# A change to a kernel

A Trainium2 kernel in Tile for eight cores. Each change is traced through the code before it is run; then its result is given, and at the end why.

## The inputs

From the reference program:

~~~python
D_MODEL = 2048
BATCH = 1
SEQ = 512
DEPTH = 1
GRID_W = 64
ROPE_THETA = 10000.0
Q_BLOCK = 128
RMS_EPS = 1e-6
MLA_HEADS = 8
MLA_Q_RANK = 512
MLA_KV_RANK = 256
MLA_NOPE_DIM = 128
MLA_ROPE_DIM = 64
MLA_V_DIM = 128
GQA_HEADS = 8
GQA_KV_HEADS = 2
GQA_HEAD_DIM = 128
GQA_GROUP = GQA_HEADS // GQA_KV_HEADS
N_EXPERTS = 16
EC_CAPACITY = 2
EXPERT_FF = 1024
IN_WIDTHS = (
    MLA_Q_RANK,
    MLA_KV_RANK,
    MLA_ROPE_DIM,
    GQA_HEADS * GQA_HEAD_DIM,
    GQA_KV_HEADS * GQA_HEAD_DIM,
    GQA_KV_HEADS * GQA_HEAD_DIM,
    D_MODEL,
    D_MODEL,
)
IN_COLS = sum(IN_WIDTHS)
IN_SPLITS = tuple(int(s) for s in np.cumsum(IN_WIDTHS)[:-1])
kernel_name = "hybrid_mla_gqa_axial_ec_moe_encoder"
_drawn_inputs = setup_float32
def setup_float32(seed: int = 0) -> dict:
    key = jax.random.key(0)
    ks = jax.random.split(key, 24)
    f32 = jnp.float32
    L = DEPTH
    def w(k, shape, fan_in):
        return jax.random.normal(k, shape, f32) * (fan_in ** -0.5)
    def gain(k, shape):
        return 1.0 + 0.02 * jax.random.normal(k, shape, f32)
    return {
        "x": jax.random.normal(ks[0], (BATCH, SEQ, D_MODEL), f32),
        "c": jax.random.normal(ks[1], (BATCH, D_MODEL), f32),
        "w_ada": w(ks[2], (L, D_MODEL, 6 * D_MODEL), D_MODEL),
        "b_ada": 0.02 * jax.random.normal(ks[3], (L, 6 * D_MODEL), f32),
        "g_mix": gain(ks[4], (L, D_MODEL)),
        "w_in": w(ks[5], (L, D_MODEL, IN_COLS), D_MODEL),
        "g_cq": gain(ks[6], (L, MLA_Q_RANK)),
        "g_ckv": gain(ks[7], (L, MLA_KV_RANK)),
        "w_uq": w(ks[8], (L, MLA_Q_RANK, MLA_HEADS * (MLA_NOPE_DIM + MLA_ROPE_DIM)), MLA_Q_RANK),
        "w_ukv": w(ks[9], (L, MLA_KV_RANK, MLA_HEADS * (MLA_NOPE_DIM + MLA_V_DIM)), MLA_KV_RANK),
        "g_qn": gain(ks[10], (L, GQA_HEAD_DIM)),
        "g_kn": gain(ks[11], (L, GQA_HEAD_DIM)),
        "w_br_a": w(ks[12], (L, MLA_HEADS * MLA_V_DIM, D_MODEL), MLA_HEADS * MLA_V_DIM),
        "w_br_b": w(ks[13], (L, GQA_HEADS * GQA_HEAD_DIM, D_MODEL), GQA_HEADS * GQA_HEAD_DIM),
        "w_out": w(ks[14], (L, D_MODEL, D_MODEL), D_MODEL),
        "g_ffn": gain(ks[15], (L, D_MODEL)),
        "w_router": w(ks[16], (L, D_MODEL, N_EXPERTS), D_MODEL),
        "w_e_gate": w(ks[17], (L, N_EXPERTS, D_MODEL, EXPERT_FF), D_MODEL),
        "w_e_up": w(ks[18], (L, N_EXPERTS, D_MODEL, EXPERT_FF), D_MODEL),
        "w_e_down": w(ks[19], (L, N_EXPERTS, EXPERT_FF, D_MODEL), EXPERT_FF),
        "g_final": gain(ks[20], (D_MODEL,)),
    }
def setup_float32(seed=0):
    import zlib
    import numpy as np
    out = dict(_drawn_inputs(seed))
    spreads = {}
    factors = {'g_mix': 6.085,
     'g_cq': 8.0,
     'g_ckv': 8.0,
     'g_qn': 8.0,
     'g_kn': 7.905,
     'g_ffn': 2.917,
     'g_final': 2.875}
    for name, (base, spread) in spreads.items():
        noise = np.random.default_rng([zlib.crc32(name.encode()), seed]).standard_normal(out[name].shape)
        drawn = base * np.exp(spread * noise) if base else spread * noise
        out[name] = __import__('jax').numpy.asarray(drawn.astype(out[name].dtype))
    for name, factor in factors.items():
        out[name] = (out[name] * factor).astype(out[name].dtype)
    return out
def setup_inputs():
    return {k: jnp.asarray(v).astype(jnp.bfloat16) for k, v in setup_float32(0).items()}
~~~

## The kernel

This version passes the check below. Parts that the changes do not touch are left out, as marked.

~~~python
import numpy as np
import concourse.bass as bass
from concourse.libnrt import PhysicalAddress, get_dma_mask_from_physical, logical_to_physical_core_id
from concourse import mybir
BF = mybir.dt.bfloat16
F16 = mybir.dt.float16
F32 = mybir.dt.float32
AF = mybir.ActivationFunctionType
OP = mybir.AluOpType
AX = mybir.AxisListType
EIGHT = ("core_a", "core_b", "hbm")
GROUPS = [list(range(8))]
EPS = 1e-6
def input_shard_spec():
    return {
        "g_cq": (None, EIGHT),
        "g_ckv": (None, EIGHT),
        "w_e_gate": (None, EIGHT, None, None),
        "w_e_up": (None, EIGHT, None, None),
        "w_e_down": (None, EIGHT, None, None),
    }
def _tables():
    t = np.arange(512)
    f = (10000.0 ** (-np.arange(32, dtype=np.float32) / 32)).astype(np.float32)
    def ang(pos):
        return pos.astype(np.float32)[:, None] * f[None, :]
    a1, ar, ac = ang(t), ang(t // 64), ang(t % 64)
    tab = np.stack(
        [np.cos(ar), np.cos(ac), np.sin(ar), np.sin(ac), np.cos(a1), np.sin(a1)], 1
    )
    return np.ascontiguousarray(
        tab.reshape(4, 128, 192).transpose(1, 0, 2).astype(np.float32)
    )
def _consts():
    i = np.arange(128)
    pair = np.zeros((128, 128), np.float32)
    pair[i, i] = 1
    pair[i, (i + 64) % 128] = 1
    tri = (i[None, :] > i[:, None]).astype(np.float32)
    iota = np.tile(np.arange(64, dtype=np.float32)[None], (128, 1))
    ind = np.zeros((128, 2), np.float32)
    ind[0:64, 0] = 1
    ind[64:96, 1] = 1
    return np.concatenate([pair, tri, iota, ind], 1)
def kernel(tc, ins, outs):
    nc = tc.nc
    out = outs[0][0]
    pid = nc.sync.partition_id()
    vpid = nc.vector.partition_id()
    tabs_d = nc.inline_tensor(_tables(), name="rope_tabs")
# ... lines 51 to 54 left out
    with es:
# ... lines 56 to 59 left out
        def ps(dtype=F32, tag="ps"):
            return pp.tile(
                [128, 512 if dtype == F32 else 1024], dtype, tag=tag, bufs=6 if tag == "ps" else 2, name=tag
            )
        uid = [0]
        def wt(shape, dtype, tag=None, bufs=1):
            uid[0] += 1
            nm = f"{tag or 't'}_{uid[0]}"
            return cpool.tile(shape, dtype, tag=tag or nm, bufs=bufs, name=nm)
        def at(kb, shape, dtype):
            uid[0] += 1
            nm = f"ar{kb}_{uid[0]}".replace(".", "p")
            return arena.tile(shape, dtype, tag=nm, bufs=1, name=nm, offset=int(kb * 1024))
        def act(o, i, func=AF.Copy, **kw):
            return nc.scalar.activation(o, i, func, **kw)
        def vts(o, i, s1, op0, s2=None, op1=None, eng=None, **kw):
            e = eng or nc.vector
            if op1 is None:
                return e.tensor_scalar(o, i, s1, None, op0, **kw)
            return e.tensor_scalar(o, i, s1, s2, op0, op1, **kw)
        def vtt(o, a, b, op, eng=None):
            return (eng or nc.vector).tensor_tensor(o, a, b, op)
        def vstt(o, a, s, b, op0, op1, **kw):
            return nc.vector.scalar_tensor_tensor(o, a, s, b, op0, op1, **kw)
        mm = nc.tensor.matmul
        tr = nc.tensor.transpose
        chain = []
        SYNC = mybir.DependencyInfo(
            mybir.DependencyClass.Sync, mybir.DependencyReason.DATA
        )
        def nbytes(ap):
            n = 2
            for d in ap.shape:
                n *= d
            return n
        def wload(o, i, k=1250000, free=False, after=None):
            d = nc.sync.dma_start(out=o, in_=i)
            n = nbytes(o)
            if after is not None:
                tc.add_manual_dep(d.ins, after.ins.name, SYNC, reason="order")
            if not free:
                left = k - n
                for p, m in reversed(chain):
                    left -= m
                    if left < 0:
                        tc.add_manual_dep(d.ins, p.ins.name, SYNC, reason="throttle")
                        break
            chain.append((d, n))
            return d
        def group(dsts):
            return tc.collective(replica_groups=GROUPS, shared_outs=[d[:] for d in dsts], sems=len(dsts))
        pend = {}
        def send(cc, j, pairs, **kw):
            inc = 0
            for d, s in pairs:
                inc += cc.remote_dma_broadcast_einops(d, s, remote_sem=cc.sems[j], **kw)
            pend.setdefault(id(cc), []).append((j, inc, [d for d, _ in pairs]))
        def settle(cc):
            for j, inc, ds in pend.pop(id(cc)):
                cc.wait_inc(cc.sems[j], inc, acquire=ds)
        AG = dict(repeat="R p f -> S p R f")
        def rstd_pow(o, ss, scale):
            vts(o, ss, scale, OP.mult, EPS, OP.add)
            nc.gpsimd.tensor_tensor(o, o, mhalf[:, 0 : o.shape[1]], OP.pow)
        idn = wt([128, 128], F32)
        mhalf = wt([128, 16], F32)
        nc.gpsimd.memset(mhalf[:], -0.5)
        xbf = at(0, [128, 4, 2048], BF)
        xr = ins["x"][0].rearrange("(t p) c -> t p c", p=128)
        rows = wt([128, 128], BF)
        for a, b, nm in ((0, 16, "c"), (16, 112, "b_ada"), (112, 128, "g_mix")):
            nc.sync.dma_start(out=rows[a:b], in_=ins[nm][0].rearrange("(t p) -> t p", p=128))
        nc.sync.dma_start(out=idn[:], in_=idn_d[:, :])
        for t in range(4):
            wload(xbf[:, t], xr[t], free=True)
        wada1 = at(16, [128, 16, 2, 256], BF)
        wadar = ins["w_ada"][0].rearrange("(t p) c -> p t c", p=128)
        for kk in range(4):
            for j in range(2):
                wload(
                    wada1[:, kk * 4 : kk * 4 + 4, j],
                    wadar[:, kk * 4 : kk * 4 + 4, bass.ds(pid * 256 + j * 2048, 256)],
                    free=True,
                )
        gqk = wt([128, 2, 128], BF)
        wload(gqk[:, 0], ins["g_qn"].broadcast_to([128, 128]), free=True)
        wload(gqk[:, 1], ins["g_kn"].broadcast_to([128, 128]), free=True)
        gA = wt([96, 1], BF)
        wload(gA[0:64], ins["g_cq"].rearrange("a b -> b a"), free=True)
        wload(gA[64:96], ins["g_ckv"].rearrange("a b -> b a"), free=True)
        wz = at(160, [128, 16, 264], BF)
        wv = at(168.25, [128, 16, 128], BF)
        winr = ins["w_in"][0].rearrange("(t p) c -> p t c", p=128)
        kvh = pid // 4
        for kk in range(1):
# ... lines 155 to 160 left out
        wrt = wt([128, 16, 16], BF)
        wload(wrt[:], ins["w_router"][0].rearrange("(t p) e -> p t e", p=128), free=True)
        wrt_own = wt([128, 2, 16], BF)
        wload(
            wrt_own[:],
            ins["w_router"][0][bass.ds(pid * 256, 256), :].rearrange("(t p) e -> p t e", p=128),
            free=True,
        )
        gffn_own = wt([128, 2], BF)
        wload(
            gffn_own[:],
            ins["g_ffn"][:, bass.ds(pid * 256, 256)].rearrange("a (t p) -> p (a t)", p=128),
            free=True,
        )
        xown = wt([128, 4, 256], BF)
        wload(xown[:], ins["x"][0][:, bass.ds(pid * 256, 256)].rearrange("(t p) c -> p t c", p=128), free=True)
        tabs = at(176, [128, 4, 6, 32], F32)
        wload(tabs[:].rearrange("p t a f -> p t (a f)"), tabs_d[:, :, :])
        cst = wt([128, 322], F32)
        wload(cst[:], cst_d[:, :], free=True)
        pairt, tri, iota, ind = cst[:, 0:128], cst[:, 128:256], cst[:, 256:320], cst[0:96, 320:322]
        wzero = at(190, [128, 512], BF)
        nc.gpsimd.memset(wzero[:], 0.0)
        pw = ps(tag="pg")
        for _ in range(16):
            mm(pw[:], lhsT=wzero[:, 0:128], rhs=wzero[:], start=True, stop=True)
        es_s = ExitStack()
        es_s.enter_context(
# ... lines 189 to 195 left out
        def stat_a(t):
            act(jk[:, 0:1536], xbf[:, t, 0:1536], AF.Square, accum_out=ssx[:, t, 0:1])
            vstt(jk[:, 1536:2048], xbf[:, t, 1536:2048], 1.0, xbf[:, t, 1536:2048], OP.mult, OP.mult, accum_out=ssx[:, t, 1:2])
        def stat_b(t):
            r = rstdx[:, t : t + 1]
            vtt(r, ssx[:, t, 0:1], ssx[:, t, 1:2], OP.add)
            rstd_pow(r, r, 1.0 / 2048)
        def stat_c(t):
            r = rstdx[:, t : t + 1]
            dgh = at(186 + t * 0.5, [128, 128], BF)
            dgl = at(186.25 + t * 0.5, [128, 128], BF)
            vts(dgh[:], idn[:], r, OP.mult)
            vstt(dgl[:], idn[:], r, dgh[:], OP.mult, OP.subtract)
            diag[t] = (dgh, dgl)
        rowsf = at(192, [128, 128], F32)
        nc.vector.tensor_copy(rowsf[:], rows[:])
        p0 = ps()
        tr(p0[:, 0:128], rowsf[:], idn[:])
        cols = wt([128, 128], F32)
        th = wt([128, 16], F32)
# ... lines 216 to 220 left out
        stat_b(0)
        vstt(scf[:], th[:], 1.0, cols[:, 0:16], OP.add, OP.mult)
        vts(scf[:], scf[:], 0.5, OP.mult)
        nc.vector.tensor_copy(sc2[:, :, 0], scf[:])
        vtt(sc2[:, :, 1], scf[:], sc2[:, :, 0], OP.subtract)
        b3 = cols[:].rearrange("p (s t) -> p s t", t=16)
        idh = wt([128, 128], F16)
        nc.vector.tensor_copy(idh[:], idn[:])
        mown = wt([128, 4], F32)
        pm = ps(tag="pg")
        def mod1(kk):
            for j in range(2):
                for ct in range(2):
                    o = (j * 2 + ct) * 8 + kk * 2
                    for k in range(kk * 4, kk * 4 + 4):
                        mm(
                            pm[:, o : o + 2],
                            lhsT=wada1[:, k, j, ct * 128 : (ct + 1) * 128],
                            rhs=sc2[:, k],
                            start=k == kk * 4,
                            stop=k == kk * 4 + 3,
                        )
# ... lines 243 to 280 left out
        def modcols(w, o, tag="ps"):
            p = ps(tag=tag)
            for ct in range(2):
                for k in range(16):
                    mm(
                        p[:, ct * 2 : ct * 2 + 2],
                        lhsT=w(k, ct),
                        rhs=sc2[:, k],
                        start=k == 0,
                        stop=k == 15,
                    )
            return nc.vector.tensor_reduce(o, p[:, 0:4].rearrange("p (c h) -> p c h", h=2), AX.X, OP.add)
        mall = wt([128, 8, 4], F32)
        with group([mall]) as cc:
            mod1(3)
            mod_last = nc.vector.tensor_reduce(mown[:], pm[:, 0:32].rearrange("p (j h) -> p j h", h=8), AX.X, OP.add)
            send(cc, 0, [(mall[:], mown[:])], **AG)
            settle(cc)
# ... lines 299 to 308 left out
        for s in range(4):
            wload(
                wuq[:, s],
                ins["w_uq"][0].rearrange("(R s p) c -> s R p c", R=8, s=4)[s][
                    :, :, bass.ds(pid * 192, 192)
                ],
            )
        for s in range(2):
            wload(
                wukv[:, s],
                ins["w_ukv"][0].rearrange("(R s p) c -> s R p c", R=8, s=2)[s][
                    :, :, bass.ds(pid * 256, 256)
                ],
# ... lines 322 to 333 left out
        for _ in range(8):
            mm(pw[:], lhsT=wzero[:, 0:128], rhs=wzero[:], start=True, stop=True)
        shc = wt([128, 16], F32)
        ac = wt([128, 16], F32)
        mv = mall[:].rearrange("p r (j c) -> p j r c", j=2)
        vtt(shc[:].rearrange("p (r c) -> p r c", c=2), mv[:, 0], b3[:, 1].rearrange("p (r c) -> p r c", c=2), OP.add)
        vtt(ac[:].rearrange("p (r c) -> p r c", c=2), mv[:, 1], b3[:, 2].rearrange("p (r c) -> p r c", c=2), OP.add)
        vstt(ac[:], ac[:], 1.0, b3[:, 7], OP.add, OP.mult)
        gneg = at(175, [128, 2, 128], F32)
        vts(gneg[:], gqk[:], -1.0, OP.mult, eng=nc.gpsimd)
        T1 = [at(182 + 2 * j, [128, 4, 128], F32) for j in range(2)]
        T2 = [at(186 + 2 * j, [128, 4, 128], F32) for j in range(2)]
        for j in range(2):
            for h in range(2):
                v = lambda a: a.rearrange("p t (a h f) -> p t a h f", a=2, h=2)[:, :, :, h]
                g = lambda a, hh: a[:, j].rearrange("p (a h f) -> p a h f", a=2, h=2)[:, :, hh].unsqueeze(1).broadcast_to([128, 4, 2, 32])
                vtt(v(T1[j][:]), tabs[:, :, 0:2], g(gqk, h), OP.mult, eng=nc.gpsimd)
                vtt(v(T2[j][:]), tabs[:, :, 2:4], g(gneg if h == 0 else gqk, 1 - h), OP.mult, eng=nc.gpsimd)
        cqT = at(0, [128, 4, 1024], F16)
        ckvT = at(8, [128, 2, 1024], F16)
# ... lines 354 to 358 left out
        gAf = wt([96, 1], F32)
        nc.gpsimd.tensor_copy(gAf[:], gA[:])
        lp = ps()
        zp = [ps() for _ in range(4)]
        for k in range(16):
            act(hhi[:, k], xnT[:, k], AF.Identity, scale=ac[:, k : k + 1], bias=shc[:, k : k + 1])
            hf = at(190 + 2 * (k % 2), [128, 512], F32)
            vts(hf[:], xnT[:, k], ac[:, k : k + 1], OP.mult, shc[:, k : k + 1], OP.add)
            vtt(hlo[:, k], hf[:], hhi[:, k], OP.subtract)
            for i, h in enumerate((hhi, hlo)):
# ... lines 369 to 393 left out
        def gate(m):
            p = ps(tag="pg")
            for k in range(16):
                mm(p[:], lhsT=wgt[m // 2][:, k, (m % 2) * 128 : (m % 2 + 1) * 128], rhs=hhi[:, k], start=k == 0, stop=k == 15)
                if k % 4 == 3 and k < 15:
                    yield
            act(sg[:, m], p[:], AF.Tanh, scale=0.5)
            yield
# ... lines 402 to 416 left out
        def modrest():
            for j in range(4):
                modcols(lambda k, ct: wada2[:, j, k, ct * 128 : (ct + 1) * 128], mc[:, j], tag="pg")
                yield
        xT = wt([128, 2, 512], BF)
        def xtr():
            for c in range(2):
                p = ps(tag="pg")
                for t in range(4):
                    mm(p[:, t * 128 : (t + 1) * 128], lhsT=xown[:, t, c * 128 : (c + 1) * 128], rhs=idh[:], start=True, stop=True)
                act(xT[:, c], p[:])
                yield
        def chain_of(*gens):
            for g in gens:
                yield from g
        filler = chain_of(vproj(), gate(0), gate(1), modrest(), xtr(), gate(2), gate(3))
        def fill(n):
            for _ in range(n):
                if next(filler, 0) is None:
                    continue
        fill(2)
        pss = ps()
        for t in range(4):
            mm(pss[:, t * 2 : t * 2 + 2], lhsT=sq[:, t * 128 : (t + 1) * 128], rhs=ind, start=True, stop=True)
        kk_last = nc.vector.tensor_copy(kko[:, :, 40:42], pss[:, 0:8].rearrange("p (t c) -> p t c", c=2))
        am = amine[:].rearrange("p a b -> p (a b)")
# ... lines 443 to 450 left out
        for j, nm in enumerate(("w_br_a", "w_br_b")):
            wload(
                wbr[:, 1 - j],
                ins[("w_br_b", "w_br_a")[j]][0].rearrange("(t p) c -> p t c", p=128)[
                    :, :, bass.ds(pid * 256, 256)
                ],
                after=kk_last,
            )
        for kk in range(2):
            s = slice(kk * 8, kk * 8 + 8)
            wload(
                wout[:, s],
                ins["w_out"][0].rearrange("(t p) c -> p t c", p=128)[
                    :, s, bass.ds(pid * 256, 256)
                ],
            )
        GU = []
        pre = {}
        def gu_load(e, hf, after=None):
            for nm in ("w_e_gate", "w_e_up"):
                r = ins[nm][0, e].rearrange("(t p) c -> p t c", p=128)
                ws = []
                for i in range(2):
# ... lines 474 to 483 left out
        DN = []
        DSLOT = [160, 168, 128, 136, 0, 8, 16, 24]
        def dn_load(c):
            for e in range(2):
                r = ins["w_e_down"][0, e].rearrange("(t p) (h j c) -> p t h j c", p=128, h=2, j=4)
                w = at(DSLOT[len(DN)], [128, 8, 2, 256], BF)
                for h in range(2):
                    wload(w[:, :, h], r[:, :, h, c])
                DN.append(w)
        def halves(z, h):
            return z.rearrange("p (x h f) -> p x h f", h=2, f=32)[:, :, h]
        def rope_big(j, rows_scale=None):
            rt2 = at(190, [128, 512], F32)
            tmq = at(192, [128, 512], F32)
            z = qk[j][:].rearrange("p t f -> p (t f)")
            t2 = T2[j][:].rearrange("p t f -> p (t f)")
            for h in range(2):
                vtt(halves(rt2[:], h), halves(z, 1 - h), halves(t2, h), OP.mult, eng=nc.gpsimd)
            vtt(tmq[:], z, T1[j][:].rearrange("p t f -> p (t f)"), OP.mult)
            vtt(z, tmq[:], rt2[:], OP.add)
        def sumsq(j, o):
            jq = at(192, [128, 4, 128], F32)
            act(jq[:].rearrange("p t f -> p (t f)"), qk[j][:].rearrange("p t f -> p (t f)"), AF.Square)
            nc.vector.tensor_reduce(o, jq[:], AX.X, OP.add)
        SPL = dict(qh=112, kh=114, qnh=116, knh=118, qrh=120, krh=122)
        def split(src, n, name):
            d = at(SPL[name], [n, 2, 512], F16)
            act(d[:, 0], src[0:n, :])
            vtt(d[:, 1], src[0:n, :], d[:, 0], OP.subtract)
            return d
        def rope64(z, name, o):
# ... lines 515 to 518 left out
            for h in range(2):
                vtt(zr[:].rearrange("p t (h f) -> p t h f", h=2)[:, :, h], zv[:, :, h], cos, OP.mult)
                vtt(zt[:].rearrange("p t (h f) -> p t h f", h=2)[:, :, h], zv[:, :, 1 - h], sin, OP.mult, eng=nc.gpsimd)
            for h in range(2):
                o = zr[:].rearrange("p t (h f) -> p t h f", h=2)[:, :, h]
                vtt(o, o, zt[:].rearrange("p t (h f) -> p t h f", h=2)[:, :, h], OP.add if h else OP.subtract)
            p = ps()
            for t in range(4):
                tr(p[0:64, t * 128 : (t + 1) * 128], zr[:, t], idn[:])
            return split(p, 64, name)
        rqk = wt([128, 2, 4], F32)
        sumsq(0, rqk[:, 0])
        rope_big(0)
        rstd_pow(rqk[:, 0], rqk[:, 0], 1.0 / 128)
        cq4 = cqT[:].rearrange("p s (l f) -> p s l f", l=2)
        ck4 = ckvT[:].rearrange("p s (l f) -> p s l f", l=2)
# ... lines 535 to 574 left out
        for t in range(4):
            tr(qT[:, t * 128 : (t + 1) * 128], qk[0][:, t], idn[:])
        qh = split(qT, 128, "qh")
        fill(8)
# ... lines 579 to 589 left out
        rope_big(1)
        rstd_pow(rqk[:, 1], rqk[:, 1], 1.0 / 128)
        vtt(qk[1][:], qk[1][:], rqk[:, 1].unsqueeze(2).broadcast_to([128, 4, 128]), OP.mult)
        sst = wt([128, 8], F32)
        ksv = kall[:].rearrange("p r (t c) -> p t c r", c=42)
        nc.vector.tensor_reduce(sst[:].rearrange("p (t c) -> p t c", c=2), ksv[:, :, 40:42], AX.X, OP.add)
        rc = wt([128, 2, 4], F32)
        sv = sst[:].rearrange("p (t c) -> p c t", c=2)
        for j, n in enumerate((512, 256)):
            vts(rc[:, j], sv[:, j], 1.0 / n, OP.mult, EPS, OP.add)
        rcf = rc[:].rearrange("p a b -> p (a b)")
        nc.gpsimd.tensor_tensor(rcf, rcf, mhalf[:, 0:8], OP.pow)
        scq = wt([128, 4], F32)
        vts(scq[:], rqk[:, 0], 128 ** -0.5, OP.mult)
        scm = wt([128, 4], F32)
        vts(scm[:], rc[:, 0], 192 ** -0.5, OP.mult)
        for t in range(4):
            act(va[:, t], vap[:, t * 128 : (t + 1) * 128], AF.Copy, scale=rc[:, 1, t : t + 1])
        rrow = ps()
        for t in range(4):
            mm(rrow[:, t * 128 : (t + 1) * 128], lhsT=rc[:, 1, t : t + 1].broadcast_to([128, 128]), rhs=idn[:], start=True, stop=True)
        rrs = at(190, [128, 512], F32)
        act(rrs[:], rrow[:])
# ... lines 613 to 620 left out
        for t in range(4):
            tr(kT[:, t * 128 : (t + 1) * 128], qk[1][:, t], idn[:])
        kh = split(kT, 128, "kh")
        PTs = [at(182, [128, 4, 512], F16), at(124, [128, 4, 512], F16)]
# ... lines 625 to 634 left out
        def scores(hd, t):
            pairs, scale = heads[hd][0:2]
            S = ps()
# ... lines 638 to 646 left out
            nm = wt([128, 1], F32, tag="nm", bufs=4)
            vts(nm[:], mx[:], scale[:, t : t + 1], OP.mult, -1.0, OP.mult)
            pe = at((157, 158, 159, 193)[(hd * 4 + t) % 4], [128, 512], F16)
            sm = wt([128, 1], F32, tag="sm", bufs=4)
            act(pe[:], S[:], AF.Exp, scale=scale[:, t : t + 1], bias=nm[:], accum_out=sm[:])
            rs = wt([128, 1], F32, tag="rs", bufs=4)
            nc.vector.reciprocal(rs[:], sm[:])
            dg = wt([128, 128], F16, tag="dg", bufs=4)
            vts(dg[:], idh[:], rs[:], OP.mult)
            return pe, dg
        def ptrans(hd, t, pe, dg):
            pt = ps()
            for k in range(4):
                mm(pt[:, k * 128 : (k + 1) * 128], lhsT=pe[:, k * 128 : (k + 1) * 128], rhs=dg[:], start=True, stop=True)
            dst = PTs[hd][:, :, t * 128 : (t + 1) * 128]
            s = pt[:].rearrange("p (k q) -> p k q", k=4)
            if t % 2:
                act(dst, s)
            else:
                nc.vector.tensor_copy(dst, s)
        def finish_head(hd):
            _, _, v, oT, oall = heads[hd]
            o = ps()
            for k in range(4):
                mm(o[:], lhsT=v[:, k], rhs=PTs[hd][:, k], start=k == 0, stop=k == 3)
            act(oT[:], o[:])
            send(att, hd, [(oall[:], oT[:])], **AG)
        units = [(hd, t) for hd in range(2) for t in range(4)]
        queue = []
        def drain():
            u, r = queue.pop(0)
            ptrans(*u, *r)
            if u[1] == 3:
                finish_head(u[0])
        for u in units:
            queue.append((u, scores(*u)))
            if u[0] == 1:
                fill(1)
            if len(queue) > 2:
                drain()
        fill(1)
        drain()
        fill(1)
        drain()
        settle(att)
        es_att.close()
        fill(100)
        gu_load(1, 0)
        es_m = ExitStack()
        mall2 = [at(112 + 8 * m, [128, 8, 512], F16) for m in range(2)]
        m24a = wt([128, 8, 4], F32)
        mrg = es_m.enter_context(group([*mall2, m24a]))
        for j, sx in enumerate((3, 4, 5, 6)):
            vtt(mc[:, j], mc[:, j], b3[:, sx, bass.ds(vpid * 2, 2)], OP.add)
        m24 = wt([128, 2, 2], F32)
        nc.vector.tensor_copy(m24[:, 0], mc[:, 1])
        nc.vector.tensor_copy(m24[:, 1], mc[:, 3])
        rv2 = wt([128, 2, 2], F32)
        vts(rv2[:, 0], mc[:, 0], 0.5, OP.mult)
        vstt(rv2[:, 1], mc[:, 2], 1.0, gffn_own[:], OP.add, OP.mult)
        send(mrg, 2, [(m24a[:], m24[:].rearrange("p a b -> p (a b)"))], **AG)
        sh2 = wt([128, 16], F32)
        gt2c = wt([128, 16], F32)
        es_v = ExitStack()
        es_v.enter_context(tc.manual_schedule(engines={mybir.EngineType.PE, mybir.EngineType.DVE}))
        wrf = at(184, [128, 16, 16], F32)
        nc.vector.tensor_copy(wrf[:], wrt[:])
        wrf_own = wt([128, 2, 16], F32)
        nc.vector.tensor_copy(wrf_own[:], wrt_own[:])
        vtt(wrf_own[:], wrf_own[:], rv2[:, 1].unsqueeze(2).broadcast_to([128, 2, 16]), OP.mult)
        oneb = wt([128, 1], BF)
        nc.vector.memset(oneb[:], 1.0)
        srs = wt([128, 4], F32)
        vts(srs[:], rstdx[:], 1.0, OP.min)
        pab = [[ps(), ps()] for _ in range(2)]
        for br, oall in ((0, oaall), (1, oball)):
            for m in range(2):
                for R in range(8):
                    mm(pab[br][m][:], lhsT=wbr[:, br, R, m * 128 : (m + 1) * 128], rhs=oall[:, R], start=R == 0, stop=R == 7)
        pre[96] = at(96, [128, 8, 512], BF)
        for u in range(2):
            wload(
                pre[96][:, u * 4 : u * 4 + 4],
                ins["w_e_gate"][0, 1].rearrange("(t p) c -> p t c", p=128)[:, u * 4 : u * 4 + 4, 512:1024],
            )
        for m in range(2):
            t1 = at(176, [128, 512], F32)
            vstt(t1[:], sg[:, m], 1.0, pab[0][m][:], OP.add, OP.mult)
            t2 = at(178, [128, 512], F32)
            vstt(t2[:], sg[:, 2 + m], 1.0, pab[1][m][:], OP.add, OP.mult)
            mo = at(180 + m, [128, 512], F16)
            vtt(mo[:], t1[:], t2[:], OP.add)
            send(mrg, m, [(mall2[m][:], mo[:])], **AG)
        settle(mrg)
        es_m.close()
        nc.vector.tensor_copy(sh2[:].rearrange("p (r c) -> p r c", c=2), m24a[:, :, 0:2])
        nc.vector.tensor_copy(gt2c[:].rearrange("p (r c) -> p r c", c=2), m24a[:, :, 2:4])
        p = ps()
        for k in range(16):
            mm(p[0:16, 0:1], lhsT=wrf[:, k], rhs=sh2[:, k : k + 1], start=k == 0, stop=k == 15)
        shc16 = wt([16, 1], F32)
        act(shc16[:], p[0:16, 0:1])
        p = ps()
        mm(p[:, 0:16], lhsT=shc16[:].broadcast_to([16, 128]), rhs=idn[0:16, 0:16], start=True, stop=True)
        shr = wt([128, 16], F32)
        act(shr[:], p[:, 0:16])
        gt2 = at(188, [128, 2048], F16)
        def gt2_rows(a, b):
            for g in range(a, b):
                p = ps()
                for j in range(4):
                    k = g * 4 + j
                    mm(p[:, j * 128 : (j + 1) * 128], lhsT=gt2c[:, k : k + 1].broadcast_to([128, 128]), rhs=idn[:], start=True, stop=True)
                act(gt2[:, g * 512 : (g + 1) * 512], p[:])
        gt2_rows(0, 2)
        x1 = at(160, [128, 4, 256], F32)
        x1T = at(164, [128, 2, 512], F32)
        x1gT = at(176, [128, 2, 512], F32)
        x1h = at(170, [128, 4, 256], F16)
        lgo = wt([128, 4, 17], F32)
        xall = at(128, [128, 8, 1024], F16)
        lga = at(172, [128, 8, 68], F32)
        x1s = at(145, [64, 8, 256], F32)
        es_x = ExitStack()
        xc = es_x.enter_context(group([lga, xall, x1s]))
        po = [ps() for _ in range(2)]
        for m in range(2):
            for c in range(2):
                for R in range(8):
                    wo_last = mm(
                        po[c][:],
                        lhsT=wout[:, 2 * R + m, c * 128 : (c + 1) * 128],
                        rhs=mall2[m][:, R],
                        start=m == 0 and R == 0,
                        stop=m == 1 and R == 7,
                    )
        pls = [ps(tag="pg"), ps(tag="pg")]
        sqT = []
        for c in range(2):
            vstt(x1T[:, c], po[c][:], rv2[:, 0, c : c + 1], xT[:, c], OP.mult, OP.add)
            sqT.append(at((182, 183)[c], [128, 512], BF))
            act(sqT[c][:], x1T[:, c], AF.Square)
        for c in range(2):
            for t in range(4):
                mm(pls[c][:, t * 17 : t * 17 + 16], lhsT=x1T[:, c, t * 128 : (t + 1) * 128], rhs=wrf_own[:, c], start=True, stop=True)
            for t in range(4):
                mm(pls[c][:, t * 17 + 16 : t * 17 + 17], lhsT=sqT[c][:, t * 128 : (t + 1) * 128], rhs=oneb[:], start=True, stop=True)
        lgv_ = lgo[:].rearrange("p a b -> p (a b)")
        nc.vector.tensor_copy(lgv_, pls[0][:, 0:68])
        vts(x1gT[:, 0], x1T[:, 0], rv2[:, 1, 0:1], OP.mult)
        vtt(lgv_, lgv_, pls[1][:, 0:68], OP.add)
        vts(x1gT[:, 1], x1T[:, 1], rv2[:, 1, 1:2], OP.mult)
        for t in range(4):
            pt = ps()
            for c in range(2):
                tr(pt[:, c * 128 : (c + 1) * 128], x1gT[:, c, t * 128 : (t + 1) * 128], idn[:])
            x1_last = act(x1h[:, t], pt[:, 0:256], AF.Copy, scale=srs[:, t : t + 1])
        for t in range(4):
            pt = ps()
            for c in range(2):
                tr(pt[:, c * 128 : (c + 1) * 128], x1T[:, c, t * 128 : (t + 1) * 128], idn[:])
            nc.vector.tensor_copy(x1[:, t], pt[:, 0:256])
        send(xc, 0, [(lga[:], lgo[:].rearrange("p a b -> p (a b)"))], **AG)
        send(xc, 1, [(xall[:], x1h[:].rearrange("p a b -> p (a b)"))], **AG)
        send(xc, 2, [(x1s[:], x1[:])], rearrange="R (S p) t c -> S (t p) R c", sizes=dict(p=16))
        settle(xc)
        es_x.close()
        gu_load(1, 1, after=x1_last)
        lgs = wt([128, 4, 17], F32)
        r2 = wt([128, 4], F32)
        lgv = lga[:].rearrange("p r (t c) -> p t c r", c=17)
        nc.vector.tensor_reduce(r2[:], lgv[:, :, 16], AX.X, OP.add)
        rstd_pow(r2[:], r2[:], 1.0 / 2048)
        nc.vector.tensor_reduce(lgs[:].rearrange("p a b -> p (a b)"), lga[:].rearrange("p r c -> p c r"), AX.X, OP.add)
        lg = wt([128, 4, 16], F32)
        vtt(lg[:], lgs[:, :, 0:16], r2[:].unsqueeze(2).broadcast_to([128, 4, 16]), OP.mult)
        vtt(lg[:], lg[:], shr[:].unsqueeze(1).broadcast_to([128, 4, 16]), OP.add)
        lm = wt([128, 4], F32)
        nc.vector.tensor_reduce(lm[:], lg[:], AX.X, OP.max)
        vtt(lg[:], lg[:], lm[:].unsqueeze(2).broadcast_to([128, 4, 16]), OP.subtract)
        act(lg[:], lg[:], AF.Exp)
        ls = wt([128, 4], F32)
        nc.vector.tensor_reduce(ls[:], lg[:], AX.X, OP.add)
        nc.vector.reciprocal(ls[:], ls[:])
        aff = wt([128, 4, 2], F32)
        vtt(aff[:], lg[:, :, bass.ds(vpid * 2, 2)], ls[:].unsqueeze(2).broadcast_to([128, 4, 2]), OP.mult)
        rsr = wt([128, 4], F32)
        nc.vector.reciprocal(rsr[:], srs[:])
        vtt(rsr[:], rsr[:], r2[:], OP.mult)
        trih = wt([128, 128], F16)
        nc.gpsimd.tensor_copy(trih[:], tri)
        one = wt([128, 1], F16)
        nc.vector.memset(one[:], 1.0)
        rank = wt([128, 4, 2], F32)
        rws = []
        gt2_rows(2, 4)
        for e in range(2):
            prw = ps()
            for t in range(4):
                mm(prw[:, t * 128 : (t + 1) * 128], lhsT=aff[:, t, e : e + 1].broadcast_to([128, 128]), rhs=idn[:], start=True, stop=True)
            row = at((186, 192)[e], [128, 512], F32)
            act(row[:], prw[:])
            rws.append(row)
        prks = []
        for e in range(2):
            row = rws[e]
            G = at((164, 176)[e], [128, 4, 640], F16)
            gd = G[:, :, 512:640]
            vtt(gd, row[:].rearrange("p (u q) -> p u q", u=4), aff[:, :, e : e + 1].broadcast_to([128, 4, 128]), OP.is_equal)
            vtt(gd, gd, trih[:].unsqueeze(1).broadcast_to([128, 4, 128]), OP.mult, eng=nc.gpsimd)
            for u in range(4):
                a = aff[:, u, e : e + 1]
                q = u * 128
                vts(G[:, u, 0 : q + 128], row[:, 0 : q + 128], a, OP.is_lt)
                if u < 3:
                    vts(G[:, u, q + 128 : 512], row[:, q + 128 : 512], a, OP.is_le)
            prk = ps(tag="pg")
            for t in range(4):
                for u in range(4):
                    mm(prk[:, t : t + 1], lhsT=G[:, u, t * 128 : (t + 1) * 128], rhs=one[:], start=u == 0, stop=False)
                mm(prk[:, t : t + 1], lhsT=G[:, t, 512:640], rhs=one[:], start=False, stop=True)
            prks.append(prk)
        for e in range(2):
            nc.vector.tensor_copy(rank[:, :, e], prks[e][:, 0:4])
        x1t = at(182, [128, 4, 256], F32)
        for h in range(2):
            nc.sync.dma_start(out=x1t[h * 64 : (h + 1) * 64], in_=x1s[:, h * 4 : h * 4 + 4])
        dn_load(0)
        S1 = at(153, [128, 4, 128], F16)
        S2 = at(154, [128, 4, 128], F16)
        es_v.close()
        b8 = lambda a: a.unsqueeze(2).broadcast_to([128, 8, 64])
        oneh = at(144, [128, 4, 128], F16)
        vtt(
            oneh[:].rearrange("p t (e s) -> p (t e) s", e=2),
            iota.unsqueeze(1).broadcast_to([128, 8, 64]),
            b8(rank[:].rearrange("p t e -> p (t e)")),
            OP.is_equal,
        )
        for t in range(4):
            if t < 2:
                vts(S1[:, t], oneh[:, t], rsr[:, t : t + 1], OP.mult)
            else:
                act(S1[:, t], oneh[:, t], AF.Copy, scale=rsr[:, t : t + 1])
        xg = at(178, [128, 16, 128], F16)
        for g in range(4):
            p = ps()
            for j in range(4):
                d = g * 4 + j
                for t in range(4):
                    c0 = t * 256 + (d % 2) * 128
                    mm(
                        p[:, j * 128 : (j + 1) * 128],
                        lhsT=xall[:, d // 2, c0 : c0 + 128],
                        rhs=S1[:, t],
                        start=t == 0,
                        stop=t == 3,
                    )
            for j in range(4):
                d = g * 4 + j
                if j % 2:
                    act(xg[:, d], p[:, j * 128 : (j + 1) * 128], AF.Identity, bias=sh2[:, d : d + 1])
                else:
                    vts(xg[:, d], p[:, j * 128 : (j + 1) * 128], sh2[:, d : d + 1], OP.add)
        for t in range(4):
            for e in range(2):
                act(S2[:, t, e * 64 : (e + 1) * 64], oneh[:, t, e * 64 : (e + 1) * 64], AF.Copy, scale=aff[:, t, e : e + 1])
        dn_load(1)
        acts = []
        for e in range(2):
            atl = at(156 + e, [128, 8, 64], F16)
            for hf in range(2):
                gv, uv = GU[e * 4 + hf * 2], GU[e * 4 + hf * 2 + 1]
                pg, pu = ps(), ps()
                for w, p in ((gv, pg), (uv, pu)):
                    for f in range(4):
                        for d in range(16):
                            mm(
                                p[:, f * 64 : (f + 1) * 64],
                                lhsT=w[d // 8][:, d % 8, f * 128 : (f + 1) * 128],
                                rhs=xg[:, d, e * 64 : (e + 1) * 64],
                                start=d == 0,
                                stop=d == 15,
                            )
                tg = at(158 + hf, [128, 256], F32)
                act(tg[:], pg[:, 0:256], AF.Tanh, scale=0.5)
                vstt(tg[:], tg[:], 1.0, pg[:, 0:256], OP.add, OP.mult)
                vstt(atl[:, hf * 4 : hf * 4 + 4].rearrange("p a b -> p (a b)"), tg[:], 0.5, pu[:, 0:256], OP.mult, OP.mult)
            acts.append(atl)
            if e == 0:
                dn_load(2)
                dn_load(3)
                s2p = ps(F16)
                for t in range(4):
                    tr(s2p[:, t * 128 : (t + 1) * 128], S2[:, t], idh[:])
                S2T = at(155, [128, 512], F16)
                nc.vector.tensor_copy(S2T[:], s2p[:, 0:512])
        gfin = at(72, [128, 1024], BF)
        gfr = ins["g_final"].rearrange("(o h c) -> o h c", o=1, h=2)
        for h in range(2):
            wload(gfin[h * 64 : (h + 1) * 64], gfr[:, h].broadcast_to([64, 1024]), free=True)
        gt2v = gt2[:].rearrange("p (h i c) -> p h i c", h=2, i=4)
        xo = at(68, [128, 1024], F32)
        jk2 = at(66, [128, 1024], BF)
        ssf = wt([128, 4], F32)
        x1v = x1t[:].rearrange("p r c -> p (r c)")
        ss1 = wt([128, 1], F32)
        act(jk2[:], x1v, AF.Square, accum_out=ss1[:])
        p = ps()
        mm(p[:, 0:1], lhsT=pairt, rhs=ss1[:], start=True, stop=True)
        rs1 = wt([128, 1], F32)
        rstd_pow(rs1[:], p[:, 0:1], 1.0 / 2048)
        rs1i = wt([128, 1], F32)
        nc.vector.reciprocal(rs1i[:], rs1[:])
        gr = at(76, [128, 1024], F32)
        vts(gr[:], gfin[:], rs1[:], OP.mult)
        xs = at(74, [128, 4, 256], F16)
        ratio = wt([128, 7], F32)
        fall = at(32, [128, 7, 1024], F16)
        nc.vector.memset(fall[:], 0.0)
        nc.vector.memset(ratio[:], 1.0)
        rvs = [at(48 + 4 * c, [128, 8, 256], F16) for c in range(4)]
        es_r = ExitStack()
        rsc = es_r.enter_context(tc.collective(replica_groups=GROUPS, shared_outs=[*[r[:] for r in rvs], fall[:], ratio[:]], sems=5))
        def down(c):
            p = ps()
            for e in range(2):
                for f in range(8):
                    mm(
                        p[e * 64 : (e + 1) * 64, :],
                        lhsT=acts[e][:, f],
                        rhs=DN[2 * c + e][:, f],
                        start=f == 0,
                        stop=f == 7,
                    )
            return p
        pd = down(0)
        for c in range(4):
            p = pd
            y = at(176 + c % 2, [128, 512], F16)
            vtt(y[:].rearrange("p (h c) -> p h c", h=2), p[:].rearrange("p (h c) -> p h c", h=2), gt2v[:, :, c], OP.mult)
            if c < 3:
                pd = down(c + 1)
            part = at(144 + 4 * (c % 2), [128, 2, 4, 256], F16)
            for t in range(4):
                p = ps()
                mm(p[:], lhsT=S2T[:, t * 128 : (t + 1) * 128], rhs=y[:], start=True, stop=True)
                dst = part[:, :, t]
                s = p[:].rearrange("p (h c) -> p h c", h=2)
                if t % 2:
                    act(dst, s)
                else:
                    nc.vector.tensor_copy(dst, s)
            send(
                rsc,
                c,
                [(rvs[c][h * 64 : (h + 1) * 64], part[:, h]) for h in range(2)],
                rearrange="R (S p) t c -> S (t p) R c",
                sizes=dict(p=16),
            )
        def to_first(dst, src, last=False):
            for arm in tc.SwitchCoreId([mybir.EngineType.Pool], n=128):
                me = arm.logical % 8
                phys = int(arm) % 128
                peer = lambda r: logical_to_physical_core_id(arm.logical - me + r, arm.node_id_4)
                if me:
                    pa = PhysicalAddress.from_phys(peer(0), node_id=arm.node_id_4)
                    rsc.remote_dma(
                        dst[:, me - 1],
                        src,
                        remote_sem=rsc.sems[4],
                        pid=pa.pnc,
                        routing_id=pa.rid,
                        dma_engine_mask=get_dma_mask_from_physical(phys, peer(0)),
                    )
                elif last:
                    n = sum(bin(get_dma_mask_from_physical(peer(r), phys)).count("1") for r in range(1, 8))
                    rsc.wait_inc(rsc.sems[4], 5 * n, acquire=[fall[:], ratio[:]])
        for c in range(4):
            j_, inc_, ds_ = pend[id(rsc)][c]
            rsc.wait_inc(rsc.sems[c], inc_, acquire=[rvs[c][:]])
            pr = ps(tag="pg")
            for R in range(8):
                mm(pr[:, 0:256], lhsT=idh[:], rhs=rvs[c][:, R], start=R == 0, stop=R == 7)
            cs = slice(c * 256, (c + 1) * 256)
            vtt(xo[:, cs], pr[:, 0:256], x1v[:, cs], OP.add)
            act(jk2[:, cs], xo[:, cs], AF.Square, accum_out=ssf[:, c : c + 1])
            vtt(xs[:, c], xo[:, cs], gr[:, cs], OP.mult)
            to_first(fall[:, :, c * 256 : (c + 1) * 256], xs[:, c])
        sst2 = wt([128, 1], F32)
        nc.vector.tensor_reduce(sst2[:], ssf[:], AX.X, OP.add)
        p = ps()
        mm(p[:, 0:1], lhsT=pairt, rhs=sst2[:], start=True, stop=True)
        rf = wt([128, 1], F32)
        rstd_pow(rf[:], p[:, 0:1], 1.0 / 2048)
        vtt(rf[:], rf[:], rs1i[:], OP.mult)
        to_first(ratio[:].unsqueeze(2), rf[:], last=True)
        es_r.close()
        ov = out.rearrange("(t s p) (h c) -> s h t p c", t=4, s=8, h=2)
        fo = at(0, [128, 8, 1024], BF)
        for r in range(8):
            src, sc = (fall[:, r - 1], ratio[:, r - 1 : r]) if r else (xs[:].rearrange("p a b -> p (a b)"), rf[:])
            vts(fo[:, r], src, sc, OP.mult)
            for h in range(2):
                (nc.sync, nc.scalar)[h].dma_start(out=ov[r, h], in_=fo[h * 64 : (h + 1) * 64, r])
~~~

## The check

Each version is built for the chip and then run in the instruction-level simulator with its race detector on. The run must end, and the outputs must be finite and agree with the reference within bounds. A version can fail by a data race, a semaphore race, a deadlock, NaN or inf, wrong values, a read of memory that it has not written, or a refusal by the build. The simulator fills memory that was never written with NaN and refuses most reads of bytes that still belong to an earlier tile. Tile gives a tile its slot at its first write; tiles of one tag take their slots in the order in which the code first writes them, while other ready work may be reordered; a deadlock over slots is found when the kernel is built. The race detector takes semaphore waits and drains, with what follows from them, as order. Queue order serves between TensorE's matmuls and transposes, except in the row-tile case below; on another engine it does not order a compute instruction's write after an earlier compute instruction's read, whatever the distance. It also counts as data races, when nothing orders them, two engines on one PSUM bank and 32-partition quadrant, reads included; two matmuls from different row tiles of one tiling mode into one bank and quadrant; and two Pool instructions in which different Q7 cores both read or both write the same 16 partitions, the cores being counted from each operand's start partition. A wait on an engine's compute instruction covers its earlier compute instructions. Most reads of SBUF or PSUM bytes last written under another tensor's name are refused, padding included.

## Change 1, to the kernel above

~~~diff
--- before.py
+++ after.py
@@ -804,7 +804,7 @@
         for t in range(4):
             pt = ps()
             for c in range(2):
-                tr(pt[:, c * 128 : (c + 1) * 128], x1T[:, c, t * 128 : (t + 1) * 128], idn[:])
+                tr(pt[:, c * 128 : (c + 1) * 128], x1T[:, c].rearrange("k (s t p) -> k t s p", s=8, t=4)[:, t], idn[:])
             nc.vector.tensor_copy(x1[:, t], pt[:, 0:256])
         send(xc, 0, [(lga[:], lgo[:].rearrange("p a b -> p (a b)"))], **AG)
         send(xc, 1, [(xall[:], x1h[:].rearrange("p a b -> p (a b)"))], **AG)
@@ -934,6 +934,10 @@
                 vstt(atl[:, hf * 4 : hf * 4 + 4].rearrange("p a b -> p (a b)"), tg[:], 0.5, pu[:, 0:256], OP.mult, OP.mult)
             acts.append(atl)
             if e == 0:
+                gfin = at(46, [128, 1024], BF)
+                gfr = ins["g_final"].rearrange("(o h c) -> o h c", o=1, h=2)
+                for h in range(2):
+                    wload(gfin[h * 64 : (h + 1) * 64], gfr[:, h].broadcast_to([64, 1024]), free=True)
                 dn_load(2)
                 dn_load(3)
                 s2p = ps(F16)
@@ -941,10 +945,6 @@
                     tr(s2p[:, t * 128 : (t + 1) * 128], S2[:, t], idh[:])
                 S2T = at(155, [128, 512], F16)
                 nc.vector.tensor_copy(S2T[:], s2p[:, 0:512])
-        gfin = at(72, [128, 1024], BF)
-        gfr = ins["g_final"].rearrange("(o h c) -> o h c", o=1, h=2)
-        for h in range(2):
-            wload(gfin[h * 64 : (h + 1) * 64], gfr[:, h].broadcast_to([64, 1024]), free=True)
         gt2v = gt2[:].rearrange("p (h i c) -> p h i c", h=2, i=4)
         xo = at(68, [128, 1024], F32)
         jk2 = at(66, [128, 1024], BF)
@@ -957,7 +957,8 @@
         rs1 = wt([128, 1], F32)
         rstd_pow(rs1[:], p[:, 0:1], 1.0 / 2048)
         rs1i = wt([128, 1], F32)
-        nc.vector.reciprocal(rs1i[:], rs1[:])
+        vtt(rs1i[:], rs1[:], rs1[:], OP.mult)
+        vts(rs1i[:], rs1i[:], 1.0 / 2048, OP.mult)
         gr = at(76, [128, 1024], F32)
         vts(gr[:], gfin[:], rs1[:], OP.mult)
         xs = at(74, [128, 4, 256], F16)
@@ -990,7 +991,7 @@
             part = at(144 + 4 * (c % 2), [128, 2, 4, 256], F16)
             for t in range(4):
                 p = ps()
-                mm(p[:], lhsT=S2T[:, t * 128 : (t + 1) * 128], rhs=y[:], start=True, stop=True)
+                mm(p[:], lhsT=S2T[:].rearrange("k (s t p) -> k t s p", s=8, t=4)[:, t], rhs=y[:], start=True, stop=True)
                 dst = part[:, :, t]
                 s = p[:].rearrange("p (h c) -> p h c", h=2)
                 if t % 2:
@@ -1038,14 +1039,13 @@
         p = ps()
         mm(p[:, 0:1], lhsT=pairt, rhs=sst2[:], start=True, stop=True)
         rf = wt([128, 1], F32)
-        rstd_pow(rf[:], p[:, 0:1], 1.0 / 2048)
-        vtt(rf[:], rf[:], rs1i[:], OP.mult)
+        vts(rf[:], p[:, 0:1], 2048 * EPS, OP.add, rs1i[:], OP.mult)
+        nc.gpsimd.tensor_tensor(rf[:], rf[:], mhalf[:, 0:1], OP.pow)
         to_first(ratio[:].unsqueeze(2), rf[:], last=True)
         es_r.close()
-        ov = out.rearrange("(t s p) (h c) -> s h t p c", t=4, s=8, h=2)
+        ov = out.rearrange("(r j) (h c) -> r h j c", r=8, h=2)
         fo = at(0, [128, 8, 1024], BF)
         for r in range(8):
             src, sc = (fall[:, r - 1], ratio[:, r - 1 : r]) if r else (xs[:].rearrange("p a b -> p (a b)"), rf[:])
             vts(fo[:, r], src, sc, OP.mult)
-            for h in range(2):
-                (nc.sync, nc.scalar)[h].dma_start(out=ov[r, h], in_=fo[h * 64 : (h + 1) * 64, r])
+            (nc.sync, nc.scalar)[r % 2].dma_start(out=ov[r], in_=fo[:, r])
~~~

### Trace

1. The diff, hunk by hunk.
   - a: the second transpose loop reads `x1T[:, c]` in permuted columns; it writes `pt` (tag `ps`), then `x1[:, t]`.
   - b: `gfin` moves from 72 to 46 KiB, and its two loads move into `if e == 0`, before `dn_load(2)`.
   - c: the old `gfin` block goes.
   - d: `rs1i` becomes `rs1*rs1/2048` in place of a reciprocal.
   - e: the final scatter matmul reads `S2T` in the same permuted columns.
   - f: `rf` is formed as `(p + 2048*EPS) * rs1i`, then `pow` on Pool.
   - g: `ov` is `"(r j) (h c) -> r h j c"`, with one store per `r`.

2. Hunk a. `"k (s t p) -> k t s p"` with s=8, t=4 gives p=16, and the column is s·64 + t·16 + p. For t=0 the transpose takes columns 0..15, 64..79, ..., 448..463; for t=3, 48..63, ..., 496..511. Output partition s·16+p of `x1[:, t]` therefore holds token s·64+t·16+p. The send is unchanged: `"R (S p) t c -> S (t p) R c"`, p=16. Core S receives at partition t·16+p the token S·64+t·16+p, so partition j holds token 64S+j. Before, it was t·128+S·16+p. Every token lands once.

3. Does any other reader of `x1` or `x1s` assume the old order? `x1` goes only into `send(xc, 2, ...)`. `x1s` is read only by the two `x1t` loads, split by `h` on the R axis, which says nothing about tokens. `x1h`, `lgo` and `xall` come from `x1gT` and the other loop, untouched, so `rank`, `S1` and `aff` stay in natural order. The residual `x1t` is added to the expert sum, so that sum must carry the same permutation.

4. Hunk e. `S2T` columns are tokens, written by `tr(s2p[:, t * 128 : ...], S2[:, t], ...)` in natural order. The new stationary slice gives output row s·16+p = token s·64+t·16+p. `part[:, :, t]` is then sent with the same rearrange into `rvs[c]`. Partition h·64+j on core S is token 64S+j for column half h. It agrees with `x1v`, whose partition h·64+j comes from `x1t[h*64:...]`. The sums match.

5. Is the stationary operand legal as `[128, 8, 16]`? Dim 0 still steps one partition; the later dims are steps of 64 and 1 elements inside one 512-element row, 128 columns in all. The Trainium skill's SBUF page states that every later dim of an operand is an element step along the partition, and the last index reached is 448+48+15 = 511, within the row. The matmul output stays 512 fp32, one bank; the transpose output stays 128 columns. Whether the builder insists on a two-dimensional stationary operand is not settled by a printed line; `rhs=DN[2 * c + e][:, f]`, `[128, 2, 256]` into a two-dimensional output, shows that moving operands are counted by elements. This remains a small build risk.

6. Hunk b, space at 46. `gfin` is 1024·2 = 2048 bytes: 47104 to 49152. `fall` at 32 KiB is 7·1024·2 = 14336 bytes, ending at 47104 exactly. `rvs[0]` starts at 49152. No tail tile overlaps; `xo` at 68, `jk2` at 66, `gr` at 76 and `xs` at 74 lie elsewhere.

7. Who held 46–48 before, and is it finished when `e == 0` ends? The slots of `gu_load` are left out. Printed hints: `DSLOT` puts `dn_load(2)` and `dn_load(3)` at 0..32, loaded at the same place. `pre[96]` holds `w_e_gate[0, 1]` columns 512:1024, that is e=1, hf=1. GU is 16 tiles of 8 KiB, 128 KiB. With e=1 ending near 96–128, an e=0 tenant at 40–48 is likely: its reads precede the new load in code. An e=1 tenant there would make the load wait for matmuls whose operands are needed later. The old 72 looks like an e=1 slot, which would explain the new address. This is not decided by a printed line.

8. Does the earlier load upset the throttle? `free=True` skips the limit but appends two entries of 2·64·1024 = 131072 bytes to `chain`. `dn_load(2)` pieces are 128·8·256·2 = 524288 bytes; left = 1250000−524288 = 725712, less 262144 = 463568, then the next earlier piece of 524288 goes negative, so the dependency falls on a `dn_load(1)` piece. It points backward in code. The `gfin` loads wait for older tenants, so no cycle arises if step 7 holds.

9. `gfin` is read by `vts(gr[:], gfin[:], rs1[:], OP.mult)`, after both halves (64+64 partitions, 1024 columns) are written under that name. Its source expression is unchanged.

10. Hunks d and f. Old: rf = (S/2048+EPS)^-0.5 / rs1. New: ((S+2048·EPS)·rs1²/2048)^-0.5 = (S/2048+EPS)^-0.5 / rs1. Identical. `rs1i` has no other reader, and `gr` still takes `rs1`. The operand of `pow` is positive.

11. Operands of f: VectorE reads `p[:, 0:1]`, one PSUM tensor input, with an immediate and a `[P, 1]` fp32 pointer in SBUF; the Trainium skill's VectorE page describes both scalar kinds. Pool touches only `rf` and `mhalf`, both SBUF, so its lack of PSUM access is respected. `vtt(rs1i[:], rs1[:], rs1[:], ...)` has both inputs starting at partition 0. Tile orders DVE to Pool and back, as all are tile accesses.

12. Hunk g. `ov[r]` is `[2, 64, 1024]`, strides 1024, 2048, 1; `fo[:, r]` is `[128, 1024]`. Partition h·64+j maps to row 64r+j, half h: right by steps 2 and 4. Does the shape mismatch refuse? The old store paired `[4, 16, 1024]` (unmergeable strides 262144 and 32768) with `[64, 1024]`, so unequal splits of equal element counts are built here. Slowest dims 2 and 128 may confine it to two engines, 64 rows each, far below the descriptor limit. For r=0, 3, 7 rows are 0–63, 192–255, 448–511: disjoint across the two queues. Each store follows its `vts` on `fo[:, r]`.

13. Semaphores: no send, count or wait changes; `5 * n` still covers four `xs` sends and one ratio.

14. Weighing: the permutation closes end to end, from `x1` and `part` through the unchanged rearrange to `ov`. The riskiest new access is the early `gfin` write at 46 KiB; bounded by `fall` ending at 46 and `rvs` starting at 48, with its earlier tenant probably an e=0 weight already consumed. The three-dimensional stationary operand is the smaller risk. A pass is forecast.

Verdict before the run: it passes the check (chance of passing: 82 in 100).

### Result

The version was refused by the build.

~~~text
AssertionError: matmul: the stationary operand (lhsT) lowers to [[1024, 128], [64, 8], [1, 16]], which must be a [K, M] pattern with exactly one free dimension (got 3 dims including the partition dim); slice or rearrange lhsT so its free dims merge (the compiler back end: "RHS AP can only have one free dimension")
~~~

## Trying a fix

Step 5 left open whether a stationary operand may have two free dimensions; the build says no. The partition step 1024 is a row of `x1T`, 2·512 elements, so the line is hunk a's `tr`, whose input is the stationary side; `[64, 8], [1, 16]` are s and p. Hunk e's `lhsT` repeats the slip with row 512. Both need the tokens permuted in storage beforehand.

~~~diff
--- before.py
+++ after.py
@@ -802,8 +802,16 @@
                 tr(pt[:, c * 128 : (c + 1) * 128], x1gT[:, c, t * 128 : (t + 1) * 128], idn[:])
             x1_last = act(x1h[:, t], pt[:, 0:256], AF.Copy, scale=srs[:, t : t + 1])
+        x1P = []
+        for c in range(2):
+            xp = at((186, 192)[c], [128, 512], F32)
+            nc.vector.tensor_copy(
+                xp[:].rearrange("k (t s p) -> k t s p", t=4, s=8),
+                x1T[:, c].rearrange("k (s t p) -> k t s p", s=8, t=4),
+            )
+            x1P.append(xp)
         for t in range(4):
             pt = ps()
             for c in range(2):
-                tr(pt[:, c * 128 : (c + 1) * 128], x1T[:, c].rearrange("k (s t p) -> k t s p", s=8, t=4)[:, t], idn[:])
+                tr(pt[:, c * 128 : (c + 1) * 128], x1P[c][:, t * 128 : (t + 1) * 128], idn[:])
             nc.vector.tensor_copy(x1[:, t], pt[:, 0:256])
         send(xc, 0, [(lga[:], lgo[:].rearrange("p a b -> p (a b)"))], **AG)
@@ -945,5 +953,8 @@
                     tr(s2p[:, t * 128 : (t + 1) * 128], S2[:, t], idh[:])
                 S2T = at(155, [128, 512], F16)
-                nc.vector.tensor_copy(S2T[:], s2p[:, 0:512])
+                nc.vector.tensor_copy(
+                    S2T[:].rearrange("k (t s p) -> k t s p", t=4, s=8),
+                    s2p[:, 0:512].rearrange("k (s t p) -> k t s p", s=8, t=4),
+                )
         gt2v = gt2[:].rearrange("p (h i c) -> p h i c", h=2, i=4)
         xo = at(68, [128, 1024], F32)
@@ -992,5 +1003,5 @@
             for t in range(4):
                 p = ps()
-                mm(p[:], lhsT=S2T[:].rearrange("k (s t p) -> k t s p", s=8, t=4)[:, t], rhs=y[:], start=True, stop=True)
+                mm(p[:], lhsT=S2T[:, t * 128 : (t + 1) * 128], rhs=y[:], start=True, stop=True)
                 dst = part[:, :, t]
                 s = p[:].rearrange("p (h c) -> p h c", h=2)
~~~

Each stationary slice is now 128 adjacent columns holding tokens s·64+t·16+p, so both permutations still meet. The new tiles take 2 KiB each at 186 and 192, beside `gt2` at 188 to 192; `row` takes those bytes only after the transposes. The copies have three free dimensions. What the first refusal may have hidden is the early `gfin` at 46 KiB, whose earlier tenant is not printed, and the reshaped final store. A pass is likelier than not. Chance of passing: 77 in 100.

The patched version passed the check.

The pass confirms both permutations, the new bytes at 186 and 192, the early `gfin` load and the reshaped store, though only together: no run tested a hunk alone, and the patched version was not run on a chip. The patch cures the fault. Beyond its data it adds only the waits that come with placing its new tiles at 186 and 192: they wait for the last use of earlier tiles on those bytes, and the `row` tiles wait for the transposes. It gives up permuting inside the operand's access pattern: two new copies and 4 KiB hold the tokens of `x1T` in the new order.

## Why change 1 failed

The deciding rule comes from the build's message: a stationary operand is a `[K, M]` pattern with exactly one free dimension. The data of a TensorE transpose is that operand too. Two free dims merge only where the outer step equals the inner span; here the outer step is 64 and the inner span 16. Before the change both lines sliced 128 adjacent columns, which lower to one dim.

On a chip. The build refuses this version, so no program exists and nothing reaches a chip.

The trace in hindsight. Step 5 reached the right place and left it open as a small build risk. Its SBUF rule about later dims staying inside the row bounds addresses and says nothing of how many free dims a stationary operand may have.

Its other support, `rhs=DN[2 * c + e][:, f]`, proves nothing: that is a moving operand, and its 2·256 elements are contiguous, so they merge into one dim of 512. Every printed lhsT of the passing kernel, such as `wbr[:, br, R, m * 128 : (m + 1) * 128]`, has one free dimension.

Step 12 misstates a stride: the old `ov[r, h]` steps 262144 over `t` and 2048 over `p`; 32768 belongs to `s`. Its conclusion that they do not merge stands. Step 3 misplaces `lgo`: it is summed from `pls`, whose matmuls read `x1T` and `sqT`, not `x1gT`. Those matmuls are unchanged, so its conclusion stands too. What step 8 says of the throttle holds only for the first piece of `dn_load(2)`: for the second, 725712 − 524288 − 131072 − 131072 is negative, so that piece waits for the first `gfin` load. That load also comes earlier in the code.

Step 14 ranked the stationary operand below the `gfin` write as a risk, and the operand is what the build refused; the patched version passes with `gfin` still at 46. It also bears out the permutation algebra of steps 2 to 4, with the permutation moved into storage.

To carry over. When a change rearranges the lhsT of a matmul or the data of a TensorE transpose, lower the slice to step and count pairs and see whether its free dims merge into one; a moving operand with several dims, or one whose dims merge, is no evidence for it.
